# Modulated residual block with Fourier, state-space and MLP branches

A Trainium2 kernel in Tile, and a series of changes to it. Each change is traced through the code, then its result is given.

One core runs the block over 512 tokens of width 2048; every large product is three matmuls over high and low float32r parts (`mm3`). `Stream` loads weight units on the sync queue up to two units past the current one, splits them for `W.take()`, and carries the 64 plain `mod_units` entries that accumulate in `macc` and fill columns 32 to 95 of `modT`. `Slots` numbers each `sl.run` and places callbacks in it: the `pe` list first, then the body, then the `post` list, then the generators. The Fourier pieces, the sixteen state-space groups of `stages`, the `norms` and the evacuations are laid into these slots around the products. Tile generates the waits from tile accesses and slot reuse.

## The inputs

The reference program's inputs, by name, type and shape:

~~~text
x: float32 [1, 512, 2048]
c: float32 [1, 2048]
ctx: float32 [1, 256, 2048]
c_ctx: float32 [2048]
w_mod: float32 [1, 2048, 12288]
b_mod: float32 [1, 12288]
w_in: float32 [1, 2048, 6144]
lam_re: float32 [1, 2, 64, 64]
lam_im: float32 [1, 2, 64, 64]
log_step: float32 [1, 2, 64]
ssm_b_re: float32 [1, 2, 64, 64, 16]
ssm_b_im: float32 [1, 2, 64, 64, 16]
ssm_c_re: float32 [1, 2, 64, 16, 64]
ssm_c_im: float32 [1, 2, 64, 16, 64]
d_skip: float32 [1, 1024]
w_glu: float32 [1, 1024, 1024]
w_ps: float32 [1, 1024, 2048]
w_pf: float32 [1, 1024, 2048]
w_o: float32 [1, 2048, 2048]
ln1_g: float32 [1, 2048]
ln1_b: float32 [1, 2048]
w_up: float32 [1, 2048, 8192]
w_down: float32 [1, 8192, 2048]
ln2_g: float32 [1, 2048]
ln2_b: float32 [1, 2048]
~~~

## The kernel

This version passes the check below. Parts that the changes do not touch are left out, as marked.

~~~python
import math
import numpy as np
import concourse.bass as bass
import concourse.tile as tile
from concourse import mybir
F32 = mybir.dt.float32
F32R = mybir.dt.float32r
I32 = mybir.dt.int32
AF = mybir.ActivationFunctionType
OP = mybir.AluOpType
D = 2048
T = 512
TC = 256
KT = D // 128
ALPHA = 2.0 ** 0.25
EPS = 1e-5
SL = 8
NJ, NJC = T // SL, TC // SL
NP = NJ + NJC
NDIR = (4, 2, 2, 2, 2, 2, 2, 2)
NF = 5 * NJ
def _consts():
# ... lines 23 to 50 left out
def layout(x, c, ctx, c_ctx, w_mod, b_mod, w_in, lam_re, lam_im, log_step, ssm_b_re, ssm_b_im,
           ssm_c_re, ssm_c_im, d_skip, w_glu, w_ps, w_pf, w_o, ln1_g, ln1_b, w_up, w_down, ln2_g, ln2_b):
    A = lambda v: np.asarray(v)
    C = np.ascontiguousarray
# ... lines 55 to 64 left out
    o["bmodT"] = C(A(b_mod)[0].reshape(96, 128).T)
    wi = A(w_in)[0].reshape(KT, 128, 48, 128)
    o["wf"] = C(wi[:, :, 8:14].reshape(8, 2, 128, 6, 128).transpose(0, 2, 3, 1, 4)).reshape(8, 128, 1536)
    wi = wi.transpose(2, 1, 0, 3).reshape(48, 128, 2048)
    o["wi"] = C(np.concatenate([wi[14:16], wi[0:8], wi[32:48], wi[16:32]], 0))
    def narrow(w):
        n = w.shape[1] // 128
        return C(w.reshape(8, 128, n, 128).transpose(2, 1, 0, 3).reshape(n // 2, 2, 128, 1024)
                 .transpose(0, 2, 1, 3)).reshape(n // 2, 128, 2048)
    o["wglu"] = narrow(A(w_glu)[0])
    o["wps"] = narrow(A(w_ps)[0])
    rows = []
    for g in range(4):
# ... lines 78 to 84 left out
    def par(v):
        s = v.reshape(2, 16, 4, 64).transpose(3, 1, 0, 2).reshape(64, 128)
        p = v.reshape(2, 16, 2, 2, 64).transpose(3, 4, 1, 0, 2).reshape(128, 64)
        return C(np.concatenate([np.concatenate([s, s], 0), p], 1))
    o["lamr"], o["lami"] = par(lr), par(li)
    o["lstp"] = par(np.repeat(ls[:, :, None], 64, 2))
    def bc(a, b):
        v = np.concatenate([a, b], 0)
        return C(v.reshape(128, 2, 16, 4, 16).transpose(2, 0, 1, 3, 4)).reshape(16, 128, 128)
# ... lines 94 to 101 left out
class Stream:
    def __init__(self, nc, raw, hi, lo, nraw, ahead):
        self.nc, self.raw, self.hi, self.lo = nc, raw, hi, lo
        self.nraw, self.ahead = nraw, ahead
        self.units, self.jobs = [], []
        self.loaded, self.njob, self.nload = {}, 0, 0
        self.ready, self.low = [], nc.vector
        self.pins = set()
    def add(self, ap, cuts=None):
        u = len(self.units)
        self.units.append(ap)
        if cuts is None:
            w = ap.shape[1] // 2
            cuts = ((0, w), (w, w))
        for c, w in cuts:
            self.jobs.append((u, c, w))
    def plain(self, ap, f, hold=False):
        self.jobs.append((len(self.units), f, hold))
        self.units.append(ap)
    def load(self):
        u = self.nload
        self.nload += 1
        ap = self.units[u]
        t = self.raw.tile([128, 2048], F32, name="raw", tag="raw")
        w = ap.shape[-1] * (ap.shape[1] if len(ap.shape) == 3 else 1)
        d = t[:, :w]
        self.nc.sync.dma_start(d if len(ap.shape) == 2 else d.rearrange("p (a b) -> p a b", a=ap.shape[1]), ap)
        self.loaded[u] = t
    def fill(self, n=None):
        cur = self.jobs[self.njob][0] if self.njob < len(self.jobs) else len(self.units)
        while self.nload < min([len(self.units)] + [u + (n or self.nraw) for u in {cur} | self.pins]):
            self.load()
    def step(self):
# ... lines 135 to 139 left out
        else:
            r = self.loaded[u][:, c:c + w]
            h = self.hi.tile([128, 1024], F32R, name="whi", tag="whi")
            l = self.lo.tile([128, 1024], F32R, name="wlo", tag="wlo")
# ... lines 144 to 147 left out
    def pump(self):
        self.fill()
        if self.jobs[self.njob][0] in self.loaded and self.njob < len(self.jobs) and callable(self.jobs[self.njob][1]):
            self.step()
    def prepare(self):
        while self.njob < len(self.jobs) and len(self.ready) < 1 + self.ahead:
            c, hold = self.jobs[self.njob][1:]
            if callable(c) and hold:
                break
            self.step()
    def take(self):
        self.prepare()
        return self.ready.pop(0)
class Slots:
    def __init__(self):
        self.now, self.pe, self.post, self.gens = 0, {}, {}, []
    def later(self, k, f, pe=False):
        (self.pe if pe else self.post).setdefault(self.now + k, []).append(f)
    def gen(self, g, rate):
        f = [g, rate, 0.0]
        self.gens.append(f)
        return f
    def run(self, body=None):
        for f in self.pe.pop(self.now, []):
            f()
        if body is not None:
            body()
        while self.now in self.post:
            for f in self.post.pop(self.now):
                f()
        for f in list(self.gens):
            f[2] += f[1]
            while f[2] >= 1:
                f[2] -= 1
                try:
                    next(f[0])
                except StopIteration:
                    self.gens.remove(f)
                    break
        assert self.now not in self.pe and self.now not in self.post
        self.now += 1
    def flush(self, *gens):
        while any(g in self.gens for g in gens) or (not gens and (self.pe or self.post or self.gens)):
            self.run()
        if gens:
            self.settle()
    def settle(self):
        while self.pe or self.post:
            self.run()
def trunk(tc, I, out, dbg=None):
    nc = tc.nc
    V, S, G, P, Q = nc.vector, nc.scalar, nc.gpsimd, nc.tensor, nc.sync
    pools = []
    def pool(name, bufs=1, side="left", **k):
        p = tc.tile_pool(name=name, bufs=bufs, side=side, **k)
        h = p.__enter__()
        pools.append(p)
        return h, p
    def close(p):
        pools.remove(p)
        p.__exit__(None, None, None)
    ms = tc.manual_schedule()
    ms.__enter__()
    def show(name, ap):
        if dbg is not None and name in dbg:
            Q.dma_start(dbg[name], ap)
# ... lines 214 to 219 left out
    def mmps(name="mm"):
        return psum.tile([128, 512], F32, name=name, tag="mm", bufs=6)
    def axps(name="ax"):
        return psum.tile([128, 512], F32, name=name, tag="ax", bufs=2)
    def small(pl, w, name, bufs=2, dt=F32):
        return pl.tile([128, w], dt, name=name, tag=name, bufs=bufs)
    def const_in(name, shape):
        t = const.tile(shape, F32, name="c_" + name)
        Q.dma_start(t, I[name])
        return t
# ... lines 230 to 240 left out
    def bstats(z):
        st = const.tile([128, 4, 6], F32, name="bst", tag="bst", bufs=2)
        for k in range(4):
            V.bn_stats(st[:, k], z[:, k * 512:(k + 1) * 512])
        return st
    def moments(*stats):
        n = len(stats)
        mv = const.tile([128, 2, 2], F32, name="bmv", tag="bmv", bufs=2)
# ... lines 249 to 256 left out
    def mm3(ps, a, b, start, stop):
        (ah, al), (bh, bl) = a, b
        P.matmul(ps, ah, bh, start=start, stop=False)
        P.matmul(ps, ah, bl, start=False, stop=False)
        P.matmul(ps, al, bh, start=False, stop=stop)
    def transposes(src, alloc=axps):
        ps = alloc()
        for k in range(4):
            P.transpose(ps[:, k * 128:(k + 1) * 128], src[:, k * 128:(k + 1) * 128], ident)
        return ps
# ... lines 267 to 278 left out
    uT = uf.tile([128, 8, T], F32, name="uT")
    f1 = uf.tile([128, 2, 2, 256], F32, name="f1")
    st, st_p = pool("start")
    xn2 = st.tile([128, 8, T], F32, name="xn2")
    xnT = lambda k: uT[:, k] if k < 8 else xn2[:, k - 8]
    X = big.tile([128, 8, D], F32, name="X", tag="HM")
# ... lines 285 to 297 left out
    one01 = const.tile([128, 3], F32, name="one01")
# ... lines 299 to 301 left out
    modT = const.tile([128, 96], F32, name="modT")
    modC = const.tile([128, 32], F32, name="modC")
    mt = {}
    def mload(i):
        if i < 32:
            mt[i] = st.tile([128, 2048], F32, name="mraw", tag="mraw", bufs=3)
            Q.dma_start(mt[i], I["wmodh"][i // 4, i % 4])
    W = Stream(nc, rawp, hip, lop, 3, 2)
# ... lines 310 to 313 left out
    cc = const.tile([128, KT, 2], F32, name="cc")
# ... lines 315 to 320 left out
    def mstep(acc, w, col, first):
        if first:
            V.tensor_scalar(acc, w, col, None, op0=OP.mult)
        else:
            V.scalar_tensor_tensor(acc, w, col, acc, op0=OP.mult, op1=OP.add)
    class Mod:
        def __init__(self, q):
            self.q, self.ps, self.nd, self.accs = q, None, NDIR[q], []
        def add(self, lhs, rhs, last):
            first = self.ps is None
            if first:
                self.ps = axps("cols")
            P.matmul(self.ps[:2], lhs, rhs, start=first, stop=last)
        def unit(self, r):
# ... lines 335 to 338 left out
            for k in range(4):
# ... lines 340 to 344 left out
                if kt == 0:
                    self.accs = [st.tile([128, 512], F32, name=n, tag=n, bufs=2) for n in ("macl", "macc")]
# ... lines 347 to 349 left out
        def finish(self):
            for i, a in enumerate(self.accs):
                self.add(one01[:, i:i + 2], a, i == 1)
            self.row = st.tile([2, 512], F32, name="mrow", tag="mrow", bufs=1)
            S.activation(self.row, self.ps[:2], AF.Copy)
# ... lines 355 to 363 left out
    def features(q):
        hs = []
        for k in (2 * q, 2 * q + 1):
            h = st.tile([128, T], F32, name="hr", tag="hr", bufs=2)
# ... lines 368 to 372 left out
    def part(q, i):
        wh, wl = W.take()
        for t in range(3):
            for kk in range(2):
                k = 2 * q + kk
                c = (2 * t + kk) * 128
                mm3(keep[3 * i + t], (wh[:, c:c + 128], wl[:, c:c + 128]), (HM[:, 0, k], HM[:, 1, k]), k == 0, k == KT - 1)
    md = Mod(0)
    pos = {}
    def xpos(tt):
        for c in range(2):
            pos[tt, c] = ps = mmps()
            P.matmul(ps, psel[:64, tt * 128:(tt + 1) * 128], ptab[:64, c * 512:(c + 1) * 512], start=True, stop=True)
# ... lines 386 to 410 left out
    md.unit(0)
    xturn(0, False)
    xturn(1, False)
    W.fill(2)
    xstats((2, 3))
# ... lines 416 to 423 left out
    HM = big.tile([128, 2, KT, T], F32R, name="h", tag="HM")
# ... lines 425 to 451 left out
    show("h", raw32(HM[:, 0]))
    sl = Slots()
    later = sl.later
    macc = {}
    def mod_units():
        for c in range(2, 6):
            for s_ in range(4):
                for r in range(4):
                    yield I["wmod"][c - 2, s_, r], lambda raw, u, c=c, s_=s_, r=r: mod_unit(raw, c, s_, r)
    def mod_unit(raw, c, s_, r):
        if r == 0:
            macc[0] = const.tile([128, 512], F32, name="macc", tag="macc", bufs=2)
# ... lines 464 to 468 left out
        def row():
            ps = axps()
            P.transpose(ps[:16, :128], modT[:, 16 * c:16 * c + 16], ident)
            def post():
                t = const.tile([16, 128], F32, name="mrow")
                S.activation(t, ps[:16, :128], AF.Copy)
                Q.dma_start(dM[c // 4], t)
            later(0, post)
        def pe():
            ps = axps()
            for j in range(4):
                P.matmul(ps[:, j:j + 1], acc[:, j * 128:(j + 1) * 128], ones, start=True, stop=True)
            later(0, lambda: V.tensor_tensor(modT[:, o:o + 4], ps[:, :4], bmodT[:, o:o + 4], OP.add))
            if c in (2, 5) and s_ == 3:
                later(2, row, pe=True)
        if r == 3:
            later(3, pe, pe=True)
    mu = mod_units()
    def queue(units, nmod=0):
        done = 0
        for i, (ap, cuts) in enumerate(units):
            W.add(ap, cuts)
            while done < (i + 1) * nmod // len(units):
                W.plain(*next(mu))
                done += 1
    whole = lambda n, us: [(I[n][u], None) for u in us]
    def product(nh, rhs, kts, n=T):
        ps = mmps()
        per = kts // nh
        for h in range(nh):
            wh, wl = W.take()
            def body():
                for k in range(per):
                    kt = h * per + k
                    mm3(ps[:, :n], (wh[:, k * 128:(k + 1) * 128], wl[:, k * 128:(k + 1) * 128]), rhs(kt),
                        kt == 0, kt == kts - 1)
            sl.run(body)
        return ps
    hrhs = lambda k: (HM[:, 0, k], HM[:, 1, k])
    ff, ff_p = pool("fft", side="left")
    CTt = ff.tile([128, 4, NF], F32, name="ctt")
    STt = ff.tile([128, 4, NF], F32, name="stt")
    Q.dma_start(CTt, I["ct"].rearrange("p (a b) -> p a b", a=4))
    Q.dma_start(STt, I["st"].rearrange("p (a b) -> p a b", a=4))
    NQ = ff.tile([128, 4, 128], F32, name="NQ")
    G.memset(NQ, 0.0)
    MIR = slice(255, 63, -1)
    NM = T - NF
    queue(whole("wi", range(2)), 2)
    for m in range(2):
        ps = product(2, hrhs, KT)
        later(0, lambda ps=ps, m=m: S.activation(uT[:, 6 + m], ps, AF.Copy))
    sl.settle()
    def context(tt):
        def f(raw, u):
            W.pins.add(u)
            r, nb = moments(bstats(raw))
            S.activation(raw, raw, AF.Identity, scale=r, bias=nb)
            def pe(k4):
                ps = transposes(raw[:, k4 * 512:(k4 + 1) * 512])
                if k4 == 3:
                    W.pins.remove(u)
                later(0, lambda: S.activation(xcT[:, 4 * k4:4 * k4 + 4, tt * 128:(tt + 1) * 128],
                                              ps.rearrange("p (a b) -> p a b", a=4), AF.Copy))
            for k4 in range(4):
                later(2 + k4 // 2, lambda k4=k4: pe(k4), pe=True)
        return f
    def cfeatures():
        for k in range(KT):
            t = cw.tile([128, TC], F32, name="hcr", tag="hcr", bufs=2)
            V.tensor_scalar(t, xcT[:, k], modC[:, 16 + k:17 + k], modC[:, k:k + 1], op0=OP.mult, op1=OP.add)
            S.activation(hc[:, 0, k], t, AF.Copy)
            V.tensor_tensor(hc[:, 1, k], t, hc[:, 0, k], OP.subtract)
            if k % 2:
                yield
    for _ in range(8):
        W.plain(*next(mu))
    queue(whole("wi", range(2, 4)))
    W.plain(I["ctx"][0:128], context(0))
    queue(whole("wi", range(4, 6)))
    W.plain(I["ctx"][128:256], context(1))
    queue(whole("wi", range(6, 8)))
    queue(whole("wi", range(8, 10)), 2)
    queue(whole("wi", range(2, 10)), 4)
    queue(whole("wi", range(10, 42)), 16)
    queue(whole("wpf", range(1)))
    W.fill()
    def step1(g):
        XY = ff.tile([128, 4, 2, 128], F32, name="XY", tag="XY", bufs=2)
        o = 128 - 32 * g
        for t2 in range(2):
            ps = axps()
            for t in range(2):
                tt = 2 * t2 + t
                for c in range(2):
                    P.matmul(ps[:, t * 256:(t + 1) * 256], uT[:, 2 * g + c, tt * 128:(tt + 1) * 128],
                             f1[:, c, :, o:o + 128], start=c == 0, stop=c == 1)
            pv = ps.rearrange("p (a b c) -> p a b c", a=2, b=2)
            S.activation(XY[:, 2 * t2:2 * t2 + 2], pv, AF.Copy)
            S.activation(NQ[:, 2 * t2:2 * t2 + 2, 32 * g:32 * g + 1], pv[:, :, 1, 32 * g:32 * g + 1], AF.Copy)
        G.memset(XY[:, :, 1, 32 * g:32 * g + 1], 0.0)
        return XY
    def step2(g, XY):
        pa, pb = mmps(), mmps()
        for p_, tab, i in ((pa, CTt, 0), (pb, STt, 1)):
            for tt in range(4):
                P.matmul(p_[:, :NF], XY[:, tt, i, :], tab[:, tt], start=tt == 0, stop=tt == 3)
        def evac():
            At = ff.tile([128, NF], F32, name="At", tag="At", bufs=1)
            S.activation(At, pa[:, :NF], AF.Copy)
            for i, (op, po) in enumerate(((OP.subtract, OP.add), (OP.add, OP.subtract))):
                r = ff.tile([128, T], F32, name="fr", tag="fr", bufs=2)
                V.tensor_tensor(r[:, NM:], At, pb[:, :NF], op)
                V.tensor_tensor(r[:, :NM], At[:, MIR], pb[:, MIR], po)
                Q.dma_start(pfs[2 * g + i], r)
        evac()
    box = {}
    def piece(g):
        nxt = step1(g + 1) if g < 3 else None
        step2(g, box.pop(g))
        box[g + 1] = nxt
    def last():
        pn = mmps()
        for tt in range(4):
            P.matmul(pn[:, :NF], NQ[:, tt], CTt[:, tt], start=tt == 0, stop=tt == 3)
        nqr = ff.tile([128, T], F32, name="nqr", tag="fr", bufs=2)
        S.activation(nqr[:, NM:], pn[:, :NF], AF.Copy)
        S.activation(nqr[:, :NM], pn[:, MIR], AF.Copy)
        for g in range(4):
            Q.dma_start(pfs[2 * g + 1, 32 * g:32 * g + 1], nqr[32 * g:32 * g + 1])
    box[0] = step1(0)
    for g in range(4):
        for _ in range(2):
            W.pump()
        sl.run(lambda: piece(g))
    W.prepare()
    sl.run(last)
    close(ff_p)
    close(uf_p)
    cx, cx_p = pool("cx", side="left")
    xcT = cx.tile([128, KT, TC], F32, name="xcT")
    hc = cx.tile([128, 2, KT, TC], F32R, name="hc")
    prmp, prm_p = pool("prm", side="right")
    prm = {n: prmp.tile([128, w], F32, name="f_" + n) for n, w in
           (("cr", 128), ("cis", 128), ("ncr", 128), ("nci", 128), ("r8", 64), ("c8", 64), ("s8", 64))}
    cw, cw_p = pool("cw", side="right")
    pp_ = cw
    def fexp(x, n):
        w = x.shape[1]
        mk = lambda nm, dt=F32: pp_.tile([128, w], dt, name=nm, tag=nm, bufs=1)
        k, r, p, i = mk("e_k"), mk("e_r"), mk("e_p"), mk("e_i", I32)
        o = pp_.tile([128, w], F32, name=n, tag=n, bufs=1)
        V.tensor_scalar(o, x, -110.0, 95.0, op0=OP.max, op1=OP.min)
        V.tensor_scalar(k, o, 1.0 / math.log(2.0), 12582912.0, op0=OP.mult, op1=OP.add)
        V.tensor_scalar(k, k, -12582912.0, None, op0=OP.add)
        V.scalar_tensor_tensor(r, k, -0.693359375, o, op0=OP.mult, op1=OP.add)
        V.scalar_tensor_tensor(r, k, 2.12194440e-4, r, op0=OP.mult, op1=OP.add)
        V.tensor_scalar(p, r, 1.0 / 5040, 1.0 / 720, op0=OP.mult, op1=OP.add)
        V.tensor_tensor(p, p, r, OP.mult)
        for f in (120, 24, 6, 2, 1):
            V.scalar_tensor_tensor(p, p, 1.0 / f, r, op0=OP.add, op1=OP.mult)
        V.tensor_scalar(p, p, 1.0, None, op0=OP.add)
        V.tensor_scalar(r, k, 0.5, 12582912.0, op0=OP.mult, op1=OP.add)
        V.tensor_scalar(r, r, -12582912.0, None, op0=OP.add)
        V.tensor_tensor(k, k, r, OP.subtract)
        V.tensor_scalar(i, r, 127.0, 8388608.0, op0=OP.add, op1=OP.mult)
        V.tensor_tensor(p, p, i.bitcast(F32), OP.mult)
        V.tensor_scalar(i, k, 127.0, 8388608.0, op0=OP.add, op1=OP.mult)
        V.tensor_tensor(o, p, i.bitcast(F32), OP.mult)
        return o
    def cmul(eng, ore, oim, ar, ai, br, bi, t):
        eng.tensor_tensor(ore, ar, br, OP.mult)
        eng.tensor_tensor(t, ai, bi, OP.mult)
        eng.tensor_tensor(ore, ore, t, OP.subtract)
        eng.tensor_tensor(oim, ar, bi, OP.mult)
        eng.tensor_tensor(t, ai, br, OP.mult)
        eng.tensor_tensor(oim, oim, t, OP.add)
    def params():
        mk = lambda nm, w=192, tag=None: pp_.tile([128, w], F32, name=nm, tag=tag or nm, bufs=1)
# ... lines 648 to 650 left out
        pwt = pp_.tile([128, 16, 2, 72], F32, name="pwt")
# ... lines 652 to 663 left out
        for cc in (-6.28125, -1.93500518798828125e-3, -3.019915981956753e-7):
            V.scalar_tensor_tensor(an, k, cc, an, op0=OP.mult, op1=OP.add)
        V.tensor_scalar(an, an, 3.1415925, -3.1415925, op0=OP.min, op1=OP.max)
        S.activation(si, an, AF.Sin)
        S.activation(k, an, AF.Abs)
# ... lines 669 to 697 left out
        tp = pp_.tile([128, 16, 8, 4], F32, name="pw_t")
# ... lines 699 to 719 left out
        for _ in range(3):
# ... lines 721 to 724 left out
            V.tensor_tensor(c8, c8, u, OP.subtract)
    fpar = sl.gen(params(), 0.6)
    for m in range(8):
        ps = product(2, hrhs, KT)
        def evac(ps=ps, m=m):
            u = cw.tile([128, T], F32, name="usl", tag="usl", bufs=2)
            S.activation(u, ps, AF.Copy)
            S.dma_start(dUl[m], u)
        later(0, evac)
        if m == 4:
            fcf = sl.gen(cfeatures(), 1.5)
    sl.flush(fcf)
    W.low = G
    for m in range(8):
        ps = product(2, lambda k: (hc[:, 0, k], hc[:, 1, k]), KT, TC)
        def evac(ps=ps, m=m):
            u = cw.tile([128, T], F32, name="usl", tag="usl", bufs=2)
            S.activation(u[:, :TC], ps[:, :TC], AF.Copy)
            S.dma_start(dUc[m], u[:, :TC])
        later(0, evac)
    W.low = V
    sl.flush(fpar)
    close(cw_p)
    close(cx_p)
    ss, ss_p = pool("ssm", side="left")
    sp, sp_p = pool("gates", side="right")
    dsk = ss.tile([16, 64], F32, name="dsk")
    i16 = ss.tile([16, 16], F32, name="i16")
    Q.dma_start(dsk, I["dsk"])
    Q.dma_start(i16, I["i16"])
    def stages(gb, base):
        b, hh = divmod(gb, 2)
        g0 = 4 * gb
        o = {}
        at_ = lambda k, f, pe=False: later(max(base + k + 1, 0), f, pe)
        def load():
            o["bcs"] = ss.tile([128, 4, 2, 4, 16], F32, name="bcs", tag="bcs", bufs=1)
            Q.dma_start(o["bcs"].rearrange("p a b c d -> p (a b c d)"), I["bc"][gb])
            pk = ss.tile([128, 2, 72], F32, name="pkb", tag="pkb", bufs=3)
            Q.dma_start(pk, dPw[:, gb])
            for i, n in enumerate(("pr", "pi")):
                o[n] = pk[:, i].rearrange("p (d g n) -> p d g n", d=2, n=9)
            for n, t in prm.items():
                w = t.shape[1] // 16
                o[n] = t[:, w * gb:w * (gb + 1)].rearrange("p (d x) -> p d x", d=2)
        def loadu():
            U = o["U"] = ss.tile([128, 4, NP], F32, name="Ut", tag="Ut", bufs=3)
            for dst, src, n in ((U[:, :, :NJ], dUl, NJ), (U[:, :, NJ:], dUc, NJC)):
                Q.dma_start(dst, bass.AP(tensor=src.tensor, offset=src.offset + (b * 128 + 64 * hh) * SL * n,
                                         ap=[[n, 128], [16 * SL * n, 4], [1, n]]))
        def fbt():
            B1, B2, C1, C2 = (o["bcs"][:, i] for i in range(4))
            bt = o["bt"] = ss.tile([128, 2, 2, 4, 16], F32, name="bt", tag="bt", bufs=3)
            x1 = o["x1"] = ss.tile([128, 2, 2, 4, 16], F32, name="x1", tag="x1", bufs=2)
            t = ss.tile([128, 2, 4, 16], F32, name="btt", tag="btt", bufs=1)
            par = lambda n: o[n][:, :, :, None].to_broadcast([128, 2, 4, 16])
            V.tensor_tensor(bt[:, 0], par("cr"), B1, OP.mult)
            V.tensor_tensor(t, par("cis"), B2, OP.mult)
            V.tensor_tensor(bt[:, 0], bt[:, 0], t, OP.add)
            V.tensor_tensor(bt[:, 1], par("ncr"), B2, OP.mult)
            V.tensor_tensor(t, par("nci"), B1, OP.mult)
            V.tensor_tensor(bt[:, 1], bt[:, 1], t, OP.add)
            S.activation(x1[:, 0], C1, AF.Copy, scale=sgn)
            S.activation(x1[:, 1], C2, AF.Copy)
        def wop(e, dst, n, i, d):
            a = o[n][:, d]
            a = a[:, :, 0:SL] if d == 0 else a[:, :, 1:SL + 1]
            e.tensor_tensor(dst.rearrange("p g (c s) -> p g c s", s=SL),
                            a[:, :, None, :].to_broadcast([128, 4, 16, SL]),
                            o["bt"][:, i, d][:, :, :, None].to_broadcast([128, 4, 16, SL]), OP.mult)
        def vop(e, dst, n, i, d):
            e.tensor_tensor(dst.rearrange("p g (n c) -> p g n c", c=16),
                            o[n][:, d][:, :, :, None].to_broadcast([128, 4, 9, 16]),
                            o["x1"][:, i, d][:, :, None, :].to_broadcast([128, 4, 9, 16]), OP.mult)
        def wpool():
            o["wa"] = [ss.tile([128, 4, 128], F32, name="wa", tag="wa", bufs=3) for _ in range(2)]
            for d in range(2):
                wop(G, o["wa"][d], "pr", 0, d)
        def wdve(d):
            t = ss.tile([128, 4, 144], F32, name="tb", tag="tb", bufs=1)
            wop(V, t[:, :, :128], "pi", 1, d)
            V.tensor_tensor(o["wa"][d], o["wa"][d], t[:, :, :128], OP.add)
        def wtr(d):
            ps = axps()
            for g in range(4):
                P.transpose(ps[:, g * 128:(g + 1) * 128], o["wa"][d][:, g], ident)
            if d == 0:
                o["Wt"] = ss.tile([128, 2, 4, 128], F32, name="Wt", tag="Wt", bufs=1)
            later(0, lambda: S.activation(o["Wt"][:, d], ps.rearrange("p (a b) -> p a b", a=4), AF.Copy))
        def vpool():
            o["Vt"] = ss.tile([128, 2, 4, 144], F32, name="Vt", tag="Vt", bufs=3)
            for d in range(2):
                vop(G, o["Vt"][:, d], "pr", 0, d)
        def vdve(d):
            t = ss.tile([128, 4, 144], F32, name="tbv", tag="tb", bufs=1)
            vop(V, t, "pi", 1, d)
            V.tensor_tensor(o["Vt"][:, d], o["Vt"][:, d], t, OP.subtract)
        def pmat(h):
            if h == 0:
                o["Ps"] = ss.tile([16, 4, 240], F32, name="Ps", tag="Ps", bufs=1)
                o["ds"] = ss.tile([16, 4, 16], F32, name="ds", tag="ds", bufs=1)
# ... lines 826 to 841 left out
        def pstore():
            S.dma_start(dP[gb], o["Ps"].rearrange("p a b -> p (a b)"))
        def tload():
            o["Tt"] = ss.tile([128, 4, 128], F32, name="Tt", tag="Tt", bufs=1)
            for g in range(4):
                Q.dma_start(o["Tt"][:, g], bass.AP(tensor=dP.tensor, offset=dP.offset + gb * 16 * 960 + g * 240,
                                                   ap=[[960, 16], [16, SL], [1, 128]]))
        def etab(part):
            dg = lambda t: t.rearrange("p (d g) n -> p d g n", d=2)
            if part == 0:
                o["Er"] = ss.tile([128, 4, NP], F32, name="Er", tag="Er", bufs=2)
                o["Ei"] = ss.tile([128, 4, NP], F32, name="Ei", tag="Ei", bufs=2)
# ... lines 854 to 858 left out
            Et = ss.tile([128, 4, 32], F32, name="Et", tag="Et", bufs=1)
# ... lines 860 to 867 left out
        def drive(d):
# ... lines 869 to 872 left out
            if d == 0:
                o["re"] = ss.tile([128, 2, 2, NP], F32, name="re", tag="re", bufs=2)
                o["im"] = ss.tile([128, 2, 2, NP], F32, name="im", tag="im", bufs=2)
# ... lines 876 to 887 left out
        def rot(i):
            re, im = fl(o["re"]), fl(o["im"])
            n = ("vr", "vi")[i]
            v = o[n] = ss.tile([128, 4, NP], F32, name=n, tag=n, bufs=1)
            t = ss.tile([128, 4, NP], F32, name="vt", tag="vt", bufs=1)
# ... lines 893 to 896 left out
        def scan():
            for n, v in (("re", "vr"), ("im", "vi")):
                h = fl(o[n])
                for k in range(4):
                    V.tensor_tensor_scan(h[:, k], o["r8"][:, k // 2, k % 2:k % 2 + 1].to_broadcast([128, NP]),
                                         o[v][:, k], 0.0, OP.mult, OP.add)
        def back(i):
            s_ = slice(NJC - 1, NP - 1)
            hr, hi = fl(o["re"]), fl(o["im"])
            if i == 0:
                o["Hs"] = ss.tile([128, 2, 4, NJ], F32, name="Hs", tag="Hs", bufs=1)
            pa, pb, op = ((hr, hi, OP.subtract), (hi, hr, OP.add))[i]
            v = ss.tile([128, 4, NP], F32, name="bv", tag=("vr", "vi")[i], bufs=1)
            t = ss.tile([128, 4, NP], F32, name="bt_", tag="vt", bufs=1)
# ... lines 911 to 919 left out
        def readout():
            ps = axps()
            for g in range(4):
                y = ps[:, g * NJ:(g + 1) * NJ]
                P.matmul(y, o["Tt"][:, g], o["U"][:, g, :NJ], start=True, stop=False)
                P.matmul(y, o["Vt"][:, 0, g, 16:144], o["Hs"][:, 0, g], start=False, stop=False)
                P.matmul(y, o["Vt"][:, 1, g, 0:128], o["Hs"][:, 1, g], start=False, stop=True)
            def post():
                Y = ss.tile([128, 4 * NJ], F32, name="Y", tag="Y", bufs=1)
                S.activation(Y, ps[:, :4 * NJ], AF.Copy)
                S.dma_start(bass.AP(tensor=dY.tensor, offset=dY.offset + gb * 4 * 8192, ap=[[NJ, 128], [8192, 4], [1, NJ]]),
                            Y.rearrange("p (g j) -> p g j", g=4))
            later(0, post)
        def yload():
            o["yT"] = ss.tile([128, SL, NJ], F32, name="yT", tag="yT", bufs=1)
            for g in range(8):
                Q.dma_start(o["yT"][16 * g:16 * g + 16],
                            bass.AP(tensor=dY.tensor, offset=dY.offset + (8 * b + g) * 8192,
                                    ap=[[NJ, 16], [16 * NJ, SL], [1, NJ]]))
        def gelu(i):
            y = o["yT"][:, ::-1]
            if i == 0:
                o["yv"] = ss.tile([128, SL, NJ], F32, name="yv", tag="yv", bufs=1)
            v = o["yv"]
            if i == 0:
                S.activation(v, y, AF.Square)
                S.activation(v, v, AF.Copy, scale=0.044715, bias=1.0)
            elif i == 1:
                V.tensor_tensor(v, v, y, OP.mult)
            elif i == 2:
                S.activation(v, v, AF.Tanh, scale=math.sqrt(2.0 / math.pi))
            elif i == 3:
                V.scalar_tensor_tensor(v, v, 1.0, y, op0=OP.add, op1=OP.mult)
            elif i == 4:
                S.activation(v, v, AF.Copy, scale=0.5)
                S.dma_start(dG[b], v.rearrange("p a b -> p (a b)"))
        for k, f, *a in ((-3, load), (0, fbt), (1, wpool), (2, vpool), (2, wdve, 0), (3, wdve, 1),
                         (3, etab, 0), (4, etab, 1), (5, etab, 2), (4, vdve, 0), (5, vdve, 1), (4, loadu),
                         (8, rot, 0), (9, rot, 1), (9, scan), (8, pstore), (9, tload), (10, back, 0), (11, back, 1)):
            at_(k, lambda f=f, a=a: f(*a))
        for k, f, *a in ((4, wtr, 0), (5, wtr, 1), (6, drive, 0), (7, drive, 1), (7, pmat, 0), (7, pmat, 1),
                         (13, readout)):
            at_(k, lambda f=f, a=a: f(*a), pe=True)
        if hh == 1:
            at_(14, yload)
            for i, k in enumerate((16, 17, 17, 18, 18)):
                at_(k, lambda i=i: gelu(i))
    for gb in range(16):
        stages(gb, 4 * gb)
    for m in range(32):
        ps = product(2, hrhs, KT)
        def evac(ps=ps, m=m):
            t = sp.tile([128, 512], F32, name="sg", tag="sp", bufs=2)
            S.activation(t, ps, AF.Sigmoid)
            S.dma_start(sgs[m], t)
        later(0, evac)
    def fparts(i):
        def f(raw, u):
            for k in range(4 * i, 4 * i + 4):
                r = raw[:, (k % 4) * 512:(k % 4 + 1) * 512]
                S.activation(HM[:, 0, k], r, AF.Copy)
                V.tensor_tensor(HM[:, 1, k], r, HM[:, 0, k], OP.subtract)
        return f
    for i in range(2):
        W.plain(pfs[4 * i:4 * i + 4].rearrange("k p t -> p k t"), fparts(i), hold=True)
    queue(whole("wpf", range(1, 8)))
    queue(whole("wglu", range(4)), 4)
    queue(whole("wps", range(8)), 8)
    queue(whole("wo", range(16)), 4)
    queue(whole("wo", range(8, 16)))
    for _ in range(2):
        W.pump()
    def gparts(b):
        t = sp.tile([128, 512], F32, name="gtl", tag="sp", bufs=2)
        Q.dma_start(t, dG[b])
        S.activation(HM[:, 0, 8 + b], t, AF.Copy)
        V.tensor_tensor(HM[:, 1, 8 + b], t, HM[:, 0, 8 + b], OP.subtract)
    for b in range(6):
        later(2 + b, lambda b=b: gparts(b))
    for m in range(16):
        sf = sp.tile([128, 512], F32, name="sfl", tag="pfl", bufs=2)
        Q.dma_start(sf, sgs[m])
        ps = product(1, hrhs, 8)
        def evac(ps=ps, m=m, sf=sf):
            V.tensor_tensor(sf, sf, ps, OP.mult)
            later(0, lambda: S.dma_start(mfs[m], sf))
        later(0, evac)
    sl.settle()
    for b in (6, 7):
        gparts(b)
    close(sp_p)
    close(prm_p)
    close(ss_p)
    gl, gl_p = pool("glu", side="left")
    ys = gl.tile([128, 2, 8, T], F32R, name="ys")
    sp, sp_p = pool("merge", side="right")
    for m in range(8):
        gt = sp.tile([128, 512], F32, name="gt", tag="gt", bufs=2)
        Q.dma_start(gt, dG[m])
        ps = product(1, lambda k: hrhs(8 + k), 8)
        def evac(ps=ps, m=m, gt=gt):
            t = sp.tile([128, 512], F32, name="gs", tag="sgt", bufs=3)
            S.activation(t, ps, AF.Sigmoid)
            V.tensor_tensor(t, t, gt, OP.mult)
            S.activation(ys[:, 0, m], t, AF.Copy)
            V.tensor_tensor(ys[:, 1, m], t, ys[:, 0, m], OP.subtract)
        evac()
    show("ys", raw32(ys[:, 0]))
    for m in range(16):
        sgt = sp.tile([128, 512], F32, name="sgt", tag="sgt", bufs=3)
        mft = sp.tile([128, 512], F32, name="mft", tag="mft", bufs=3)
# ... lines 1031 to 1033 left out
        def evac(ps=ps, m=m, sgt=sgt, mft=mft):
            V.tensor_tensor(sgt, sgt, ps, OP.mult)
            V.tensor_tensor(sgt, sgt, mft, OP.add)
            S.activation(HM[:, 0, m], sgt, AF.Copy)
            V.tensor_tensor(HM[:, 1, m], sgt, HM[:, 0, m], OP.subtract)
        if m < 15:
            later(0, evac)
        else:
            evac()
    sl.settle()
    close(sp_p)
    close(gl_p)
    show("mg", raw32(HM[:, 0]))
    zp, zp_p = pool("z", side="left")
    Z = zp.tile([128, 4, D], F32, name="Z")
    stt = zp.tile([128, 4, 4, 6], F32, name="stt")
    lnp, lnp_p = pool("ln", side="right")
    wo, wo_p = pool("wo", side="right")
    m2 = wo.tile([128, D], F32, name="m2")
    Q.dma_start(m2, dM[0:1].rearrange("o a b -> o (a b)").to_broadcast([128, D]))
    def wo_block(cb, tts):
# ... lines 1055 to 1057 left out
        def fetch(tt):
            x = xp[tt] = wo.tile([128, 512], F32, name="xr", tag="xr", bufs=4)
            Q.dma_start(x, I["x"][tt * 128:(tt + 1) * 128, cs])
            t = wo.tile([128, 512], F32, name="pos", tag="pos", bufs=2)
            Q.dma_start(t, I["posr"][:, cs] if cb < 2 else
                        I["posc"][tt * 128:(tt + 1) * 128, cb * 512 - 1024:cb * 512 - 512])
            G.tensor_tensor(x, x, t, OP.add)
        for hf in range(8):
# ... lines 1066 to 1068 left out
            def body():
                for tt in tts:
                    ts = slice(tt * 128, (tt + 1) * 128)
                    for k in range(2):
                        kt = 2 * hf + k
                        mm3(pss[tt], (HM[:, 0, kt, ts], HM[:, 1, kt, ts]),
                            (wh[:, k * 512:(k + 1) * 512], wl[:, k * 512:(k + 1) * 512]), kt == 0, kt == KT - 1)
            sl.run(body)
        def evac(tt):
            V.tensor_tensor(Z[:, tt, cs], pss[tt], m2[:, cs], OP.mult)
            V.scalar_tensor_tensor(Z[:, tt, cs], xp[tt], ALPHA, Z[:, tt, cs], op0=OP.mult, op1=OP.add)
            V.bn_stats(stt[:, tt, cb], Z[:, tt, cs])
        for i, tt in enumerate(tts):
            later(i // 2, lambda tt=tt: evac(tt))
    def norms(tts):
        st2 = {}
        quad = lambda c: slice(c * 512, (c + 1) * 512)
        for tt in tts:
# ... lines 1087 to 1090 left out
            st2[tt] = const.tile([128, 4, 6], F32, name="bst", tag="bst", bufs=2)
            yield
        for c in range(4):
            gb = []
            for n in ("g1", "b1"):
                t = lnp.tile([128, 512], F32, name="gb", tag="gb", bufs=3)
                Q.dma_start(t, I[n][:, quad(c)].to_broadcast([128, 512]))
                gb.append(t)
            for tt in tts:
                z = Z[:, tt, quad(c)]
                V.tensor_tensor(z, z, gb[0], OP.mult)
                G.tensor_tensor(z, z, gb[1], OP.add)
            yield
            for tt in tts:
                V.bn_stats(st2[tt][:, c], Z[:, tt, quad(c)])
        for tt in tts:
# ... lines 1107 to 1109 left out
            for k4 in range(4):
                n2 = lnp.tile([128, 512], F32, name="n2", tag="n2", bufs=2)
                S.activation(n2, z[:, k4 * 512:(k4 + 1) * 512], AF.Identity, scale=r, bias=nb)
                def pe(k4=k4, n2=n2, ts=ts):
                    ps = transposes(n2)
                    def post():
                        hr = lnp.tile([128, 4, 128], F32, name="hr2", tag="hr2", bufs=1)
# ... lines 1117 to 1122 left out
                    later(0, post)
                later(1, pe, pe=True)
                yield
            Q.dma_start(dX[tt], z)
    for b in range(8):
        queue(whole("wup", range(8 * b, 8 * b + 8)), 2 if 0 < b < 5 else 0)
        if b == 0:
            queue(whole("wup", range(8)))
        if b < 7:
            queue(whole("wdn", range(8 * b, 8 * b + 8)), 2 if 0 < b < 5 else 0)
        else:
            queue(whole("wdn", range(56, 64)))
            queue([(I["wdn"][56 + u], None if u % 2 == 0 else ((0, 1024),)) for u in range(8)])
            queue([(I["wdn"][56 + u][:, 1024:], ((0, 1024),)) for u in range(1, 8, 2)])
    for cb in range(2):
        wo_block(cb, range(4))
    for cb in (2, 3):
        wo_block(cb, (0, 1))
    fa = sl.gen(norms((0, 1)), 1.0)
    for cb in (2, 3):
        wo_block(cb, (2, 3))
    sl.flush(fa)
    close(wo_p)
    ml, ml_p = pool("mlp", side="left")
    at = {}
    def up(m, t0, t1):
        n = t1 - t0
        ps = product(2, lambda k: (HM[:, 0, k, t0:t1], HM[:, 1, k, t0:t1]), KT, n)
        def evac():
            if t0 == 0:
                at[m] = (ml.tile([128, T], F32R, name="ah", tag="ah", bufs=8),
                         ml.tile([128, T], F32R, name="al", tag="al", bufs=8))
            ah, al = at[m]
            r = ml.tile([128, T], F32, name="rl", tag="rl", bufs=2)
            S.activation(r[:, :n], ps[:, :n], AF.Relu)
            V.tensor_tensor(r[:, :n], r[:, :n], r[:, :n], OP.mult)
            S.activation(ah[:, t0:t1], r[:, :n], AF.Copy)
            V.tensor_tensor(al[:, t0:t1], r[:, :n], ah[:, t0:t1], OP.subtract)
        return evac
    def down(tts, hfs, pss):
        for hf in hfs:
            wh, wl = W.take()
            def body():
                for tt in tts:
                    ts = slice(tt * 128, (tt + 1) * 128)
                    for k in range(2):
                        kt = 2 * hf + k
                        mm3(pss[tt], (at[kt][0][:, ts], at[kt][1][:, ts]),
                            (wh[:, k * 512:(k + 1) * 512], wl[:, k * 512:(k + 1) * 512]),
                            hf == hfs[0] and k == 0, hf == hfs[-1] and k == 1)
            sl.run(body)
    fb = sl.gen(norms((2, 3)), 1.0)
    for m in range(8):
        ev = up(m, 0, 256)
        later(0, ev)
    sl.flush(fb)
    close(lnp_p)
    show("h2", raw32(HM[:, 0]))
# ... lines 1181 to 1183 left out
    def plus(ps, tt, cb, first):
        z = Z[:, tt, cb * 512:(cb + 1) * 512]
        if first:
            S.activation(z, ps, AF.Copy)
        else:
            V.tensor_tensor(z, z, ps, OP.add)
    m5p, m5p_p = pool("m5", side="right")
    m5 = m5p.tile([128, D], F32, name="m5")
    def residual():
        for cb in range(4):
            cs = slice(cb * 512, (cb + 1) * 512)
            for tt in range(4):
                x1 = m5p.tile([128, 512], F32, name="x1", tag="x1", bufs=1)
# ... lines 1197 to 1214 left out
    for m in range(8):
        ev = up(m, 0, T)
        later(0, ev) if m < 7 else ev()
        if m == 0:
            fr = sl.gen(residual(), 1.5)
    sl.flush(fr)
    F = big.tile([128, 8, D], F32, name="F", tag="HM")
    Q.dma_start(F[:, 0], I["g2"].to_broadcast([128, D]))
    Q.dma_start(F[:, 1], I["b2"].to_broadcast([128, D]))
    def accum(ps, tt, cb, stats):
        cs = slice(cb * 512, (cb + 1) * 512)
        t = ml.tile([128, 512], F32, name="dt", tag="rl", bufs=2)
        V.tensor_tensor(t, ps, m5[:, cs], OP.mult)
        V.tensor_tensor(Z[:, tt, cs], Z[:, tt, cs], t, OP.add)
        if stats:
            V.bn_stats(stt[:, tt, cb], Z[:, tt, cs])
# ... lines 1231 to 1244 left out
    def finals():
        yield
        for tt in (0, 1):
            yield from final(tt, 1024)
    ff_ = sl.gen(finals(), 0.5)
    for cb in range(4):
        pss = {tt: mmps() for tt in (2, 3)}
        down((2, 3), range(3), pss)
        for tt in (2, 3):
            later(tt - 2, lambda ps=pss[tt], tt=tt, cb=cb: accum(ps, tt, cb, False))
    sl.flush(ff_)
    ws = [W.take() for _ in range(4)]
    for tt in (2, 3):
# ... lines 1258 to 1270 left out
def kernel(**inputs):
    import concourse.bacc as _bacc
    from concourse.bass_utils import run_bass_kernel_spmd as _run
    nc = _bacc.Bacc("TRN2", target_bir_lowering=False, num_devices=1)
    arrays = {"in_" + n: a for n, a in layout(**inputs).items()}
    aps = {n[3:]: nc.dram_tensor(n, a.shape, mybir.dt.from_np(a.dtype), kind="ExternalInput").ap()
           for n, a in arrays.items()}
    out = nc.dram_tensor("out", (T, D), F32, kind="ExternalOutput").ap()
# ... lines 1279 to 1284 left out
~~~

## The check

Each version is built for the chip and then run in the instruction-level simulator with its race detector on. The run must end, and the outputs must be finite and agree with the reference within bounds. A version can fail by a data race (a PSUM bank conflict among them), a semaphore race, a deadlock, NaN or inf, wrong values, a read of memory that it has not written, or a refusal by the build. The simulator fills memory that was never written with NaN and refuses most reads of bytes that still belong to an earlier tile. Tile gives a tile its slot at its first write; tiles of one tag take their slots in the order in which the code first writes them, while other ready work may be reordered; a deadlock over slots is found when the kernel is built.

## Change 1, to the kernel above

This one passes the check and is taken as given; a later change starts from it.

~~~diff
--- before.py
+++ after.py
@@ -541,7 +541,7 @@
             V.tensor_tensor(hc[:, 1, k], t, hc[:, 0, k], OP.subtract)
             if k % 2:
                 yield
-    for _ in range(8):
+    for _ in range(12):
         W.plain(*next(mu))
     queue(whole("wi", range(2, 4)))
     W.plain(I["ctx"][0:128], context(0))
@@ -550,7 +550,7 @@
     queue(whole("wi", range(6, 8)))
     queue(whole("wi", range(8, 10)), 2)
     queue(whole("wi", range(2, 10)), 4)
-    queue(whole("wi", range(10, 42)), 16)
+    queue(whole("wi", range(10, 42)), 14)
     queue(whole("wpf", range(1)))
     W.fill()
     def step1(g):
@@ -603,6 +603,7 @@
         sl.run(lambda: piece(g))
     W.prepare()
     sl.run(last)
+    sl.settle()
     close(ff_p)
     close(uf_p)
     cx, cx_p = pool("cx", side="left")
@@ -756,7 +757,7 @@
         b, hh = divmod(gb, 2)
         g0 = 4 * gb
         o = {}
-        at_ = lambda k, f, pe=False: later(max(base + k + 1, 0), f, pe)
+        at_ = lambda k, f, pe=False: later(base + k + 3, f, pe)
         def load():
             o["bcs"] = ss.tile([128, 4, 2, 4, 16], F32, name="bcs", tag="bcs", bufs=1)
             Q.dma_start(o["bcs"].rearrange("p a b c d -> p (a b c d)"), I["bc"][gb])
@@ -965,7 +966,7 @@
             for i, k in enumerate((16, 17, 17, 18, 18)):
                 at_(k, lambda i=i: gelu(i))
     for gb in range(16):
-        stages(gb, 4 * gb)
+        stages(gb, 15 * gb // 4)
     for m in range(32):
         ps = product(2, hrhs, KT)
         def evac(ps=ps, m=m):
@@ -984,7 +985,7 @@
         W.plain(pfs[4 * i:4 * i + 4].rearrange("k p t -> p k t"), fparts(i), hold=True)
     queue(whole("wpf", range(1, 8)))
     queue(whole("wglu", range(4)), 4)
-    queue(whole("wps", range(8)), 8)
+    queue(whole("wps", range(8)), 6)
     queue(whole("wo", range(16)), 4)
     queue(whole("wo", range(8, 16)))
     for _ in range(2):
~~~

## Change 2, on top of change 1

~~~diff
--- before.py
+++ after.py
@@ -598,7 +598,7 @@
             Q.dma_start(pfs[2 * g + 1, 32 * g:32 * g + 1], nqr[32 * g:32 * g + 1])
     box[0] = step1(0)
     for g in range(4):
-        for _ in range(2):
+        for _ in range(3):
             W.pump()
         sl.run(lambda: piece(g))
     W.prepare()
~~~

The change calls `W.pump()` three times instead of twice before each of the four `piece(g)` slots. Two things are to be checked: whether each new `macc` tile's first write can wait for the older tile's delayed `pe` without blocking work that `pe` needs, and whether the `raw` loads that `fill` issues earlier only need slots whose readers can already finish.

Entries 0 and 1 of `mu` go with `wi` units 0 and 1, and the twelve plain entries are 2 to 13. With n the slot of `piece(0)`, they are now stepped three per slot from n to n+3. Entry 3 (`r == 3`) places the first `pe` at n+3, and entry 7 places the second at n+4. The third `macc` tile is first written by entry 8, ahead of slot n+2, and the fourth by entry 12, ahead of n+3; under `bufs=2` they wait for those two `pe`. P reaches both. The `ax` and `XY` slots of `piece(2)` are freed by S and P, and of the six `mm` slots `piece(2)` takes two that S emptied and `piece(3)` the two of `piece(0)`, whose V reads stand before entry 8. The first `pe`'s `ax` tile is emptied by a V add behind entry 12, but the second `pe` takes the other `ax` slot, since `piece(3)` calls no `step1`.

`fill` stops two units past the current job, so the units it displaces have been stepped already. The reads by entries 8 and 12 wait, each for its `pe`, and those behind them on V wait with them. `pe` reads `acc` and `ones`, and the pieces read tables loaded before, so a waiting raw load on Q holds back nothing P needs.

Verdict: it passes the check.

Result: the version passed the check.

## Change 3, on top of change 2

~~~diff
--- before.py
+++ after.py
@@ -966,7 +966,7 @@
             for i, k in enumerate((16, 17, 17, 18, 18)):
                 at_(k, lambda i=i: gelu(i))
     for gb in range(16):
-        stages(gb, 15 * gb // 4)
+        stages(gb, 4 * gb)
     for m in range(32):
         ps = product(2, hrhs, KT)
         def evac(ps=ps, m=m):
~~~

The change starts the stages of each `gb` at `4 * gb` instead of `15 * gb // 4`, keeping the `base + k + 3` offset. Two things are to be checked: whether `readout`, `yload` and `gelu` of the last groups finish before `gparts` reads `dG` and `ss_p` closes, and whether single-buffered tiles such as `Tt` and `Hs` are released in time at the new spacing.

Let N be the slot in which `stages` registers its work; stage k of group `gb` runs at N+4gb+k+3. For group 15 that puts `readout` at N+76, `yload` at N+77 and `gelu` at N+79 to N+81. The 32 two-slot products fill N to N+63 and the sixteen one-slot products N+64 to N+79. `dG[b]` is stored by `gelu(4)` of group 2b+1, at N+8b+25, while `gparts(b)` for b below 6 runs at N+66+b: 65 against 71 for b = 5, with wider margins below. `dG[6]` and `dG[7]` are stored at N+73 and N+81, and `sl.settle()` runs until `post` is empty. Only then come `gparts(6)`, `gparts(7)` and `close(ss_p)`.

`run` takes the `pe` list before `post`. `tload` of the next group falls on k = 13 of this one, as `post`, behind the `readout` in that slot's `pe` list, so `Tt` is read first. The next `Hs` is first written at 14. `bcs` is reloaded at 1, after `fbt` at 0. For two-slot tags the successor is 8 slots away: `etab` part 0 lands at 11, behind `back(1)` of the older group, which registered first.

Verdict: it passes the check.

Result: the version passed the check.

## Change 4, on top of change 2

~~~diff
--- before.py
+++ after.py
@@ -541,7 +541,7 @@
             V.tensor_tensor(hc[:, 1, k], t, hc[:, 0, k], OP.subtract)
             if k % 2:
                 yield
-    for _ in range(12):
+    for _ in range(8):
         W.plain(*next(mu))
     queue(whole("wi", range(2, 4)))
     W.plain(I["ctx"][0:128], context(0))
~~~

The change queues 8 instead of 12 `mod_units` entries ahead of `wi` units 2 and 3, leaving the later counts and three pumps per slot alone. Two things are to be checked: whether the queue calls together still draw all 64 entries of `mu`, so that `modT` and both `dM` rows are written, and whether `W.pump()` leaves non-callable jobs untouched once the plain entries run out.

`mod_units` has 64 entries. The calls now draw 2, 8, 2, 4, 14, 4, 6 and 4, which is 44 up to the `wo` units, and the `wup` and `wdn` calls for b = 1 to 4 add 16. The total is 60, so entries 60 to 63, all of c = 5, `s_` = 3, are never queued, and neither their `pe` nor the `row` for `dM[1]` runs. Earlier in the kernel, c = 2, 3 and 4 need 48 entries. Entries 44 to 47, all of c = 4, `s_` = 3, now go with the `wup` and `wdn` units of b = 1.

`pump` is in order: eight of twelve calls step an entry, and the other four meet a weight job whose second field is the integer 0, so `callable` is false.

What decides is when c = 4 is used. `row` carries only `c in (2, 5)` to `dM`; c = 3 and 4 serve from `modT` as shift and scale of the features `norms` builds. Both `norms` have ended by `sl.flush(fb)`, when only the first eight `wup` products have run and no unit of b = 1 has been reached. Columns 76 to 79 of `modT` are read while still unwritten.

Verdict: it reads memory that it has not written, or goes out of bounds.

Result: the version read memory that it had not written, or went out of bounds.

~~~text
RuntimeError: Attempt to read data for sbuf tensor modT_118 (id: 16) accessed memory that's uninitialized
~~~
